# A change to a kernel

A Trainium2 kernel in raw Bass. Each change is traced through the code before it is run; then its result is given, and at the end why.

## The inputs

From the reference program:

~~~python
D_MODEL = 1024
BATCH = 1
SEQ = 512
DEPTH = 1
CHUNK = 64
EPS = 1e-6
FFN_DIM = 2816
GLA_HEADS = 4
GLA_DK = D_MODEL // 2
GLA_DV = D_MODEL
GLA_HK = GLA_DK // GLA_HEADS
GLA_HV = GLA_DV // GLA_HEADS
GLA_GK_RANK = 16
GLA_GATE_NORM = 16.0
SSM_D_INNER = 2 * D_MODEL
SSM_HEADDIM = 64
SSM_HEADS = SSM_D_INNER // SSM_HEADDIM
SSM_GROUPS = 8
SSM_HPG = SSM_HEADS // SSM_GROUPS
SSM_DSTATE = 128
SSM_CONV = 4
SSM_CONV_DIM = SSM_D_INNER + 2 * SSM_GROUPS * SSM_DSTATE
ATT_HEADS = 16
ATT_HD = D_MODEL // ATT_HEADS
ATT_W = ATT_HEADS * ATT_HD
ATT_LEFT_CHUNKS = 8
ATT_MAX_REL = 256
N_BRANCH = 3
IN_SIZES = (GLA_DK, GLA_DK, GLA_DV, GLA_DV, GLA_GK_RANK, SSM_D_INNER, SSM_CONV_DIM, SSM_HEADS, ATT_W, ATT_W, ATT_W, N_BRANCH * D_MODEL)
N_IN = sum(IN_SIZES)
kernel_name = 'hybrid_gla_ssd_chunkattn_macaron'
F32 = jnp.float32
~~~

The reference program's inputs, by name, type and shape:

~~~text
x: float32 [1, 512, 1024]
ffn1_norm: float32 [1, 1024]
ffn1_w_gate: float32 [1, 1024, 2816]
ffn1_w_up: float32 [1, 1024, 2816]
ffn1_w_down: float32 [1, 2816, 1024]
mix_norm: float32 [1, 1024]
w_in: float32 [1, 1024, 15408]
gla_w_gk: float32 [1, 16, 512]
gla_b_gk: float32 [1, 512]
gla_norm: float32 [1, 256]
ssm_conv_w: float32 [1, 4, 4096]
ssm_conv_b: float32 [1, 4096]
ssm_dt_bias: float32 [1, 32]
ssm_A_log: float32 [1, 32]
ssm_D: float32 [1, 32]
ssm_norm: float32 [1, 2048]
attn_rel_bias: float32 [1, 513, 16]
gate_bias: float32 [1, 3072]
w_branch_gla: float32 [1, 1024, 1024]
w_branch_ssm: float32 [1, 2048, 1024]
w_branch_attn: float32 [1, 1024, 1024]
w_out: float32 [1, 1024, 1024]
ffn2_norm: float32 [1, 1024]
ffn2_w_gate: float32 [1, 1024, 2816]
ffn2_w_up: float32 [1, 1024, 2816]
ffn2_w_down: float32 [1, 2816, 1024]
final_norm: float32 [1024]
~~~

## The kernel

This version passes the check below. Parts that the changes do not touch are left out, as marked.

~~~python
from contextlib import ExitStack
import numpy as np
import concourse.bass as bass
from concourse import mybir
F32 = mybir.dt.float32
F32R = mybir.dt.float32r
ALU = mybir.AluOpType
ACT = mybir.ActivationFunctionType
P = 128
T = 512
D = 1024
KT = D // P
FFN = 2816
FT = FFN // P
TT = T // P
# ... lines 16 to 18 left out
NG = 8
HPG = 4
HS = NG * HPG
# ... lines 22 to 27 left out
SLAB = 1024
RING = 3
# ... lines 30 to 53 left out
class At:
# ... lines 55 to 59 left out
    def value(self):
# ... lines 61 to 96 left out
def after(name, r, j=0):
    return PER[name] * (r + 1) + j + 1
def last(name, r):
    return PER[name] * (r + 1) + PER[name] if not isinstance(r, int) or r >= 0 else PER[name]
def build(nc, a, out):
    ctx = ExitStack()
    with ctx:
# ... lines 104 to 107 left out
        UH = sb("UH", [P, KT, T], F32R, r)
        UL = sb("UL", [P, KT, T], F32R, r)
# ... lines 110 to 116 left out
        WH = sb("WH", [P, RING, SLAB], F32R)
        WL = sb("WL", [P, RING, SLAB], F32R)
# ... lines 119 to 121 left out
        ones = sb("ones", [P, P])
        after_s = sb("after_s", [P, P])
        upto_t = sb("upto_t", [P, P])
# ... lines 125 to 129 left out
        rstd4 = sb("rstd4", [P, TT])
        SC = sb("SC", [P, 32, HS])
# ... lines 132 to 159 left out
        NH = sb("NH", [P, KT, T], F32R)
        NL = sb("NL", [P, KT, T], F32R)
# ... lines 162 to 164 left out
        XT = sb("XT", [P, 2, T], F32, w)
        BT = sb("BT", [P, T], F32, w)
        CT = sb("CT", [P, T], F32, w)
        CV = sb("CV", [P, 2, T], F32, w)
        TH = sb("TH", [P, 2, T], F32, w)
        ZS = sb("ZS", [P, TT, 256], F32, w)
# ... lines 171 to 177 left out
        un = sb("un", [P, KT, T], F32, prep)
# ... lines 179 to 182 left out
        MSL = sb("MSL", [P, 2 * T], F32R, prep)
# ... lines 184 to 223 left out
        AQ, AK = [None, None], [None, None]
# ... lines 225 to 230 left out
        PT = sb("PT", [P, 2, 2 * T], F32, w)
# ... lines 232 to 242 left out
        G = ctx.enter_context(nc.psum_tensor("G", [P, 3, T], F32))
        I01 = ctx.enter_context(nc.psum_tensor("I01", [P, 2 * T], F32))
        I2 = ctx.enter_context(nc.psum_tensor("I2", [P, T], F32))
        I34 = ctx.enter_context(nc.psum_tensor("I34", [P, 2 * T], F32))
        sems = {}
        def sem(name):
            sems[name] = ctx.enter_context(nc.semaphore(name))
            return sems[name]
        slab_landed = [sem(f"slab_landed{s}") for s in range(RING)]
        split_hi, split_lo, slab_done = sem("split_hi"), sem("split_lo"), sem("slab_done")
        g_free = [sem(f"g_free{s}") for s in range(3)]
        gate_scaled, gate_ready, gate_rms, hid_ready, hh_ready, hl_ready = (
            sem("gate_scaled"), sem("gate_ready"), sem("gate_rms"), sem("hid_ready"), sem("hh_ready"), sem("hl_ready"))
        h_updated, squared, acc_updated = sem("h_updated"), sem("squared"), sem("acc_updated")
        acc_clear = sem("acc_clear")
# ... lines 258 to 264 stand in the diff
        consts, half_bias, lr_ready = sem("consts"), sem("half_bias"), sem("lr_ready")
        m_sum, m_final, mh_ready, ml_ready = sem("m_sum"), sem("m_final"), sem("mh_ready"), sem("ml_ready")
        out_ready, stored = sem("out_ready"), sem("stored")
        dt_act, dt_dve, dt_pe, dt_pool = sem("dt_act"), sem("dt_dve"), sem("dt_pe"), sem("dt_pool")
        gk_act, gk_dve, gk_pe, gk_pool = sem("gk_act"), sem("gk_dve"), sem("gk_pe"), sem("gk_pool")
        bias_landed = [sem(f"bias_landed{s}") for s in range(2)]
        bias_masked = sem("bias_masked")
        taps, pool_squared = sem("taps"), sem("pool_squared")
        for group in ROUND.values():
            for name in group:
                sem(name)
        def inc(ins, name):
            return ins.then_inc(sems[name], 1)
        HID0, GATE0, RES0 = 2, 1, 2
        def update(c):
            bank, k = c % 2, c // 2 % 2
            return (I01, I34)[c // 4][:, bank * T + k * 256:bank * T + (k + 1) * 256]
# ... lines 282 to 294 left out
        def _(sp):
# ... lines 296 to 309 left out
            with sp.Fori(1, N_SLABS // RING) as i:
                for j in range(RING):
                    n = At(j, i, RING)
                    sp.wait_ge(split_lo, n.value - (RING - 1))
# ... lines 314 to 318 left out
        def _(pool):
            for name, k in ROUND["gpsimd"].items():
                pool.sem_inc(sems[name], k)
# ... lines 322 to 343 left out
            def norm(k):
                pool.wait_ge(norm_var, k + 1)
                nc.gpsimd.tensor_tensor(rstd4[:], var4[:], minus_half[:], ALU.pow).then_inc(norm_rstd, 1)
            def da_lo(g):
                pool.wait_ge(sems["intra_done"], last("intra_done", g - 1))
# ... lines 349 to 369 left out
            def da_split():
                da = SC[:, 0:4, :].rearrange("p j h -> p (j h)")
                pool.wait_ge(dt_dve, DA_READY)
                nc.gpsimd.tensor_copy(DAH[:], da).then_inc(dt_pool, 1)
                pool.wait_ge(dt_pool, 1)
                nc.gpsimd.tensor_copy(SC[:, 24:28, :].rearrange("p j h -> p (j h)"),
                                      DAH[:].bitcast(F32)).then_inc(dt_pool, 1)
                nc.gpsimd.tensor_tensor(SC[:, 28:32, :].rearrange("p j h -> p (j h)"), da, DAH[:].bitcast(F32),
                                        ALU.subtract).then_inc(dt_pool, 1)
            for m in range(POOL_SQUARES):
# ... lines 380 to 382 left out
                dst = sq_pool if m else acc_pool
                nc.gpsimd.tensor_tensor(dst[:], h[:, m, :], h[:, m, :], ALU.mult).then_inc(pool_squared, 1)
                if m:
                    pool.wait_ge(pool_squared, 2 * m)
                    nc.gpsimd.tensor_tensor(acc_pool[:], acc_pool[:], sq_pool[:], ALU.add).then_inc(pool_squared, 1)
            norm(0)
            pool.wait_ge(wgk_landed, 3 * 16)
            nc.gpsimd.tensor_copy(WGK[:], wgk_raw).then_inc(wgk_split, 1)
            pool.wait_ge(wgk_split, 1)
            nc.gpsimd.tensor_tensor(WGK[32:64, :], wgk_raw[32:64, :], WGK[32:64, :].bitcast(F32),
                                    ALU.subtract).then_inc(wgk_split, 1)
# ... lines 394 to 405 stand in the diff
                ssm(i)
            ssm(NG - 1)
            pool.wait_ge(sems["ssm_lo"], last("ssm_lo", NG - 1))
            nc.gpsimd.memset(RM[:], 1.0).then_inc(gk_pool, 1)
            pool.wait_ge(gk_pool, 1)
            nc.gpsimd.memset(RM[:].rearrange("p (c t) -> p c t", t=CH)[:, :, 0:1], 0.0).then_inc(gk_pool, 1)
# ... lines 412 to 414 left out
            pool.wait_ge(g_free[k_last.slot], k_last.read)
# ... lines 416 to 422 left out
        def _(pe):
            for name, k in ROUND["tensor"].items():
                pe.sem_inc(sems[name], k)
            mm = nc.tensor.matmul
            def need_slab(n):
                pe.wait_ge(split_lo, n.value + 1)
            def blocks(dst, n, k0, k1, RH, RL, begin, end):
                ins = None
                for which, (W, R) in enumerate(((WH, RH), (WH, RL), (WL, RH))):
                    for k in range(k0, k1):
                        ins = mm(dst, W[:, n.slot, (k - k0) * P:(k - k0 + 1) * P], R[:, k, :],
                                      start=begin and which == 0 and k == k0,
                                      stop=end and which == 2 and k == k1 - 1)
                return ins
            def fm(dst, n, RH, RL):
                need_slab(n)
                blocks(dst, n, 0, KT, RH, RL, True, True).then_inc(slab_done, 1)
            def fm_piece(dst, n, RH, RL, piece):
                if piece == 0:
                    need_slab(n)
                which, k0 = piece // 2, piece % 2 * 4
                W, R = ((WH, RH), (WH, RL), (WL, RH))[which]
                for k in range(k0, k0 + 4):
                    ins = mm(dst, W[:, n.slot, k * P:(k + 1) * P], R[:, k, :], start=piece == 0 and k == 0,
                             stop=piece == 5 and k == KT - 1)
                if piece == 5:
                    ins.then_inc(slab_done, 1)
            def fm_fresh(dst, n, stage, source=(UH, UL, uh_ready, ul_ready)):
                RH, RL, hi_ready, lo_ready = source
                need_slab(n)
                for k in range(KT):
                    pe.wait_ge(hi_ready, 8 * stage + k + 1)
                    mm(dst, WH[:, n.slot, k * P:(k + 1) * P], RH[:, k, :], start=k == 0, stop=False)
                    mm(dst, WL[:, n.slot, k * P:(k + 1) * P], RH[:, k, :], start=False, stop=False)
# ... lines 457 to 469 stand in the diff
                                 start=which == 0 and k == 0, stop=which == 2 and k == KT - 1)
                if j == TT - 1 and which == 2:
                    ins.then_inc(slab_done, 2)
            def bank_free(wn):
                pe.wait_ge(g_free[wn.slot], wn.free)
            def bank_read(wn):
                pe.wait_ge(g_free[wn.slot], wn.read)
            def norm_total(k):
# ... lines 478 to 481 left out
                for j in range(TT):
                    if k == 0:
                        mm(I2[:, j:j + 1], acc_pool[:, j * P:(j + 1) * P], ones[:, 0:1], start=True, stop=False)
                    ins = mm(I2[:, j:j + 1], acc[:, j * P:(j + 1) * P], ones[:, 0:1], start=k > 0, stop=True)
                ins.then_inc(norm_sums, 1)
            def norm_spread(k):
                pe.wait_ge(norm_diag, k + 1)
                mm(I34[:, 0:T], ones[:], diag[:].rearrange("p j t -> p (j t)"), start=True,
                   stop=True).then_inc(norm_bc, 1)
            def ffn(f):
# ... lines 492 to 509 left out
                with pe.Fori(0, KT // 2) as i:
                    for t in range(2):
                        pe.wait_ge(h_updated, 8 * (0, 2)[f] + 2 * i + t + 1)
                        for c, (k0, k1) in enumerate(DOWN_K):
# ... lines 514 to 516 left out
                            blocks(I01[:, t * T:(t + 1) * T], n, k0, k1, HH, HL, c == 0,
                                   c == 2).then_inc(slab_done, 1)
            def half(c):
                return slice(CH * (c % 2), CH * (c % 2) + CH)
            def dt_turn():
                bank_read(At(0))
                for j in range(TT):
                    ins = nc.tensor.transpose(I01[:, j * 32:(j + 1) * 32], dtv[LR_ROWS:P, j * P:(j + 1) * P],
                                              ident[LR_ROWS:P, LR_ROWS:P])
                ins.then_inc(dt_pe, 1)
# ... lines 527 to 538 stand in the diff
                pe.wait_ge(sems["ssm_lo"], last("ssm_lo", g - 1))
                pe.wait_ge(sems["cb_masked"], last("cb_masked", g - 1))
                for j in range(TT):
                    for f in range(2):
                        nc.tensor.transpose(I01[:, j * 256 + f * P:j * 256 + (f + 1) * P],
                                            XT[:, f, j * P:(j + 1) * P], ident[:])
                for j in range(TT):
                    ins = nc.tensor.transpose(I2[:, j * P:(j + 1) * P], BT[:, j * P:(j + 1) * P], ident[:])
# ... lines 547 to 552 stand in the diff
                    mm(dst, after_r[:], MSH[:, s * T:(s + 1) * T], start=True, stop=False)
                    ins = mm(dst, after_r[:], MSL[:, s * T:(s + 1) * T], start=False, stop=True)
                inc(ins, "seg_done")
            def ssm_cb_u(g):
                pe.wait_ge(sems["b_copied"], after("b_copied", g))
                for c in range(NCH):
                    ins = mm(I2[half(c), (c // 2) * CH:(c // 2 + 1) * CH], BT[:, c * CH:(c + 1) * CH],
# ... lines 560 to 564 left out
                for c in range(4):
                    ins = mm(update(c), BK[half(c), c // 2, :], XTE[half(c), c // 2, :],
# ... lines 567 to 569 left out
                for c in range(4, 7):
                    ins = mm(update(c), BK[half(c), c // 2, :], XTE[half(c), c // 2, :],
# ... lines 572 to 613 left out
            def output_half(n, wn, half_no):
# ... lines 615 to 617 left out
                blocks(G[:, wn.slot, :], n, half_no * KT, half_no * KT + KT, SH, SL, half_no == 0,
                       half_no == 1).then_inc(slab_done, 1)
            def output_part(n, wn, k0, k1, RH, RL, begin, end, block0=0):
                for which, (W, R) in enumerate(((WH, RH), (WH, RL), (WL, RH))):
                    for k in range(k0, k1):
                        b = block0 + k - k0
                        ins = mm(G[:, wn.slot, :], W[:, n.slot, b * P:(b + 1) * P], R[:, k, :],
                                 start=begin and which == 0 and k == k0, stop=end and which == 2 and k == k1 - 1)
                if end:
                    ins.then_inc(slab_done, 1)
            ffn(0)
            fm_fresh(G[:, 0, :], At(N_SMALL), 1)
# ... lines 630 to 632 left out
            for piece in range(6):
                fm_piece(G[:, wn.slot, :], n, UH, UL, piece)
                if piece == 2:
                    norm_spread(1)
            bank_free(wn + 1)
            fm(G[:, (wn + 1).slot, :], n + 1, UH, UL)
            dt_turn()
            for t in (2, 3):
                bank_free(wn + t)
# ... lines 642 to 654 stand in the diff
                    0: lambda: ssm_turn(i), 1: lambda: ssm_cb_u(i), 3: lambda: (ssm_inter(i), ssm_intra()),
                    7: lambda: turn_back(Y, I01, ("ssm_scaled", "ssm_scaled_act"), i, "ssm_turned")})
            g = NG - 1
            n, wn = At(N_MERGE1), At(W_MERGE1)
            output(n, wn, NH, NL)
            ssm_turn(g)
# ... lines 661 to 664 left out
            output(n + 2, wn + 2, NH, NL)
            output_half(n + 3, wn + 3, 0)
            turn_back(Y, I01, ("ssm_scaled", "ssm_scaled_act"), g, "ssm_turned")
# ... lines 668 to 672 left out
            for hd in range(HG):
                dst = (I01[:, 0:T], I01[:, T:], I34[:, 0:T], I34[:, T:])[hd]
                ins = mm(dst, WGK[:, hd * P:(hd + 1) * P], LR[:], start=True, stop=True)
# ... lines 676 to 758 left out
            def att_pv(q, f):
# ... lines 760 to 764 left out
                for b in range(TT):
                    for e in range(2):
                        src = PT2[:, e, :] if b == 2 else PT[:, e, PT_OFF[b]:PT_OFF[b] + (TT - b) * P]
# ... lines 768 to 832 left out
        def _(act):
            for name, k in ROUND["scalar"].items():
                act.sem_inc(sems[name], k)
            act.sem_inc(squared, POOL_SQUARES)
            for bank in range(3):
                act.sem_inc(g_free[bank], 1)
            act.preload_act_table_set("silu_and_others")
            A = nc.scalar.activation
            def hi(n):
                if isinstance(n.value, int) and n.value >= N_SLABS:
                    return
                act.wait_ge(slab_landed[n.slot], 16 * n.turn + 16)
                if n.k >= RING:
                    act.wait_ge(slab_done, n.value - RING + 1)
                nc.scalar.copy(WH[:, n.slot, :], RAW[:, n.slot, :]).then_inc(split_hi, 1)
            def raw_hi(m, stage):
# ... lines 849 to 853 left out
                A(UH[:, bass.ds(m, 1), :].rearrange("p a t -> p (a t)"), h[:, bass.ds(m, 1), :].rearrange("p a t -> p (a t)"),
                  ACT.Copy, scale=cst[:, bass.ds((C_N1, C_NM, C_N2)[k] + m, 1)]).then_inc(uh_ready, 1)
            def square(m, k, slot, wait=True):
# ... lines 857 to 860 left out
                A(sq[:, slot, :], h[:, bass.ds(m, 1), :].rearrange("p a t -> p (a t)"), ACT.Square).then_inc(squared, 1)
# ... lines 862 to 866 left out
            def ffn(f):
                n0, nd = (N_FFN1, N_DOWN1) if f == 0 else (N_FFN2, N_DOWN2)
                act.preload_act_table_set("silu_and_others")
                def tile(ft, n, t):
# ... lines 871 to 873 left out
                    A(hid[:, t, :], hid[:, t, :], ACT.Silu).then_inc(gate_ready, 1)
# ... lines 875 to 895 left out
                for m in (KT - 2, KT - 1):
                    down(m, At(nd + 3 * m), m % 2)
            def dt_exp():
                act.wait_ge(dt_dve, DT_ABS)
                A(dtw[:, 2, :], dtw[:, 1, :], ACT.Exp, scale=-1.0).then_inc(dt_act, 1)
                A(minus_a[:], cst[:, C_ALOG:C_ALOG + HS], ACT.Exp).then_inc(dt_act, 1)
# ... lines 902 to 910 stand in the diff
                if raw:
                    act.wait_ge(g_free[wn.slot], wn.read)
                else:
                    act.wait_ge(slab_done, n.value + 1)
                act.wait_ge(sems["conv_const"], after("conv_const", p))
                act.wait_ge(sems["conv_done"], after("conv_done", p, t - 2))
                inc(A(CV[:, t % 2, :], raw_x(t) if raw else G[:, wn.slot, :], ACT.Identity,
                      bias=gconv[:, 5 * t + 4:5 * t + 5], scale=gconv[:, 5 * t + 3:5 * t + 4]), "conv_begun")
                if weights and not raw:
                    hi(n + 3)
            def conv_tanh(p, t, wn):
                if isinstance(p, int):
                    act.wait_ge(raw_taps, t + 1)
# ... lines 924 to 929 stand in the diff
                for s in range(2):
                    inc(A(TH[:, s, :], G[:, (wn + s).slot, :], ACT.Tanh, scale=0.5), "z_tanh")
                hi(n + 3)
            def ssm_copy_exp(g, n=None):
                act.wait_ge(sems["xb_turned"], after("xb_turned", g))
                act.wait_ge(sems["ssm_y"], last("ssm_y", g - 1))
                act.wait_ge(sems["group_norm"], after("group_norm", g))
                for rr in range(HPG):
                    ins = A(XD[:, :, rr * CH:(rr + 1) * CH],
                            I01[:].rearrange("p (j c) -> p j c", j=TT)[:, :, rr * CH:(rr + 1) * CH], ACT.Copy,
                            scale=ggrp[:, 2 + rr:3 + rr])
                inc(ins, "x_copied")
                act.wait_ge(sems["u_done"], last("u_done", g - 1))
                inc(nc.scalar.copy(BK[:].rearrange("p j c -> p (j c)"), I2[:]), "b_copied")
# ... lines 944 to 946 left out
                inc(A(M[:].rearrange("p j r t -> p (j r t)"), I34[:], ACT.Exp), "decay_exp")
            def squares(src, dump, dst, name, g, scale=1.0):
# ... lines 949 to 959 left out
            def evict_hi(src, dstH, k0, scale, turned, g, name):
                act.wait_ge(sems[turned], last(turned, g))
                for f in range(2):
                    inc(A(dstH[:, bass.ds(k0 + f, 1), :].rearrange("p a t -> p (a t)"), src[:, f * T:(f + 1) * T],
                          ACT.Copy, scale=scale[f]), name)
            ssm_norm_cols = [ggrp[:, f:f + 1] for f in range(2)]
            gla_norm_cols = [cst[:, C_GN + f:C_GN + f + 1] for f in range(2)]
            def gate_tanh(wn, slot, n, col):
                act.wait_ge(slab_done, n.value + 1)
                A(gate_th[:, slot, :], G[:, wn.slot, :], ACT.Tanh, bias=half_gate_bias[:, bass.ds(col, 1)],
                  scale=0.5).then_inc(g_free[wn.slot], 1)
# ... lines 971 to 974 left out
            hi(At(1))
            for m in range(POOL_SQUARES, KT):
                square(m, 0, m % 2)
            hi(At(2))
            ffn(0)
            act.preload_act_table_set("exp_and_others")
# ... lines 981 to 987 stand in the diff
            hi(At(N_SMALL + 5))
            act.wait_ge(half_bias, 1)
            def ssm_first():
                n, wn = At(N_SSM), At(W_SSM)
                conv_begin(0, 1, n + 1, wn + 1)
# ... lines 993 to 1008 stand in the diff
                    if t == 0:
                        ssm_copy_exp(inner, n + 3)
                    if t == 3:
                        ssm_squares(inner)
                    conv_tanh(p, t, wn + t)
                ssm_scale(inner)
                z_tanh(p, n + 4, wn + 4)
                evict_hi(I01, SH, 2 * inner, ssm_norm_cols, "ssm_turned", inner, "ssm_hi")
# ... lines 1017 to 1034 left out
            for hd in range(HG):
                act.wait_ge(gk_dve, 2 * (hd + 1))
                A(EX[:, hd, :], EX[:, hd, :], ACT.Exp, scale=-1.0).then_inc(gk_act, 1)
                act.wait_ge(gk_act, 2 * hd + 1)
                A(EX[:, hd, :], EX[:, hd, :], ACT.Ln, bias=1.0).then_inc(gk_act, 1)
            act.preload_act_table_set("exp_and_others")
            with act.Fori(0, 2) as i:
                for t in range(3):
                    n, wn = At(N_MERGE1 + 6 + 3 * t, i, 9), At(W_MERGE1 + 4 + 2 * t, i, 6)
                    used = wn + (-3)
                    act.wait_ge(g_free[used.slot], used.read)
# ... lines 1046 to 1057 left out
            def gla_proj(p, n, wn, inner):
                act.wait_ge(slab_done, n.value + 1)
                act.wait_ge(sems["gla_qt"], last("gla_qt", p - 1))
                nc.scalar.copy(QR[:], G[:, wn.slot, :]).then_inc(g_free[wn.slot], 1)
# ... lines 1062 to 1066 left out
                act.wait_ge(slab_done, n.value + 3)
                act.wait_ge(sems["gla_o_done"], last("gla_o_done", p - 1))
                for s in range(2):
                    nc.scalar.copy(GV[:, 2 * s:2 * s + 2, :].rearrange("p j c -> p (j c)"),
                                   G[:, (wn + 1 + s).slot, :]).then_inc(g_free[(wn + 1 + s).slot], 1)
# ... lines 1072 to 1075 left out
                act.wait_ge(slab_done, n.value + 4)
                hi(n + 6)
                act.wait_ge(slab_done, n.value + 6)
# ... lines 1079 to 1097 left out
            def att_out(q, t, n, wn):
                act.wait_ge(slab_done, n.value + t + 1)
                par, kind, f = q % 2, t % 2, t // 2
                act.wait_ge(sems["att_pv"], last("att_pv", q - 2) if q >= 2 else PER["att_pv"])
                dst = (AQ, AK)[kind][par][:, f, :]
# ... lines 1103 to 1106 left out
                ins.then_inc(g_free[(wn + t).slot], 1)
            def att_v(q, n, wn):
                act.wait_ge(slab_done, n.value + 6)
                act.wait_ge(sems["att_pv"], last("att_pv", q - 1))
                for s in range(2):
                    nc.scalar.copy(AV[s][:].rearrange("p j c -> p (j c)"),
                                   G[:, (wn + 4 + s).slot, :]).then_inc(g_free[(wn + 4 + s).slot], 1)
# ... lines 1114 to 1146 left out
            def merge2_part(nt, kind, n, wn, ahead=True):
# ... lines 1148 to 1151 left out
                if kind == 3:
                    act.wait_ge(m_final, nt + 1)
                    A(MH[:, bass.ds(nt, 1), :].rearrange("p a t -> p (a t)"),
                      merged[:, bass.ds(nt, 1), :].rearrange("p a t -> p (a t)"), ACT.Copy,
                      scale=0.5).then_inc(mh_ready, 1)
# ... lines 1157 to 1199 left out
        def _(dve):
            for name, k in ROUND["vector"].items():
                dve.sem_inc(sems[name], k)
            dve.sem_inc(hid_ready, HID0)
            dve.sem_inc(gate_scaled, GATE0)
            dve.sem_inc(h_updated, RES0)
            dve.sem_inc(acc_updated, RES0 + POOL_SQUARES)
# ... lines 1207 to 1209 left out
            def lo(n):
                if isinstance(n.value, int) and n.value >= N_SLABS:
                    return
                dve.wait_ge(split_hi, n.value + 1)
                V.tensor_tensor(WL[:, n.slot, :], RAW[:, n.slot, :], WH[:, n.slot, :].bitcast(F32),
                                ALU.subtract).then_inc(split_lo, 1)
            def accumulate(m, k, slot):
                dve.wait_ge(squared, 8 * k + m + 1)
                dve.wait_ge(acc_updated, RES0 + 8 * k + m)
                V.tensor_tensor(acc[:], acc[:], sq[:, slot, :], ALU.add).then_inc(acc_updated, 1)
# ... lines 1220 to 1222 left out
            def raw_lo(m, stage):
                dve.wait_ge(uh_ready, 8 * stage + m + 1)
                col = (C_N1, C_NM, None, C_N2)[stage]
                V.scalar_tensor_tensor(tile_of(UL, m), tile_of(h, m), cst[:, bass.ds(col + m, 1)],
                                       tile_of(UH, m).bitcast(F32), ALU.mult, ALU.subtract).then_inc(ul_ready, 1)
            def norm_rms(k):
                dve.wait_ge(norm_sums, k + 1)
                V.tensor_scalar(var4[:], I2[:, 0:TT], 1.0 / D, EPS, ALU.mult, ALU.add).then_inc(norm_var, 1)
                dve.wait_ge(norm_rstd, k + 1)
                V.tensor_tensor(diag[:], ident[:].unsqueeze(1).to_broadcast([P, TT, P]), bc(rstd4[:], P),
                                ALU.mult).then_inc(norm_diag, 1)
            def take_rms(k):
                dve.wait_ge(norm_bc, k + 1)
                V.tensor_copy(rms[:], I34[:, 0:T]).then_inc(rms_ready, 1)
                dve.wait_ge(rms_ready, k + 1)
            def residual(m, k, n, bank, scale):
                dve.wait_ge(slab_done, n.value + 1)
                V.scalar_tensor_tensor(tile_of(h, m), I01[:, bank * T:(bank + 1) * T], scale, tile_of(h, m),
                                       ALU.mult, ALU.add).then_inc(h_updated, 1)
            def ffn(f):
                n0, nd = (N_FFN1, N_DOWN1) if f == 0 else (N_FFN2, N_DOWN2)
                def tile(ft, n, t):
# ... lines 1245 to 1248 left out
                    dve.wait_ge(slab_done, n.value + 1)
                    V.tensor_tensor(hid[:, t, :], G[:, n.slot, :], rms[:], ALU.mult).then_inc(gate_scaled, 1)
# ... lines 1251 to 1253 left out
                    dve.wait_ge(slab_done, n.value + 2)
# ... lines 1255 to 1257 left out
                    V.tensor_tensor(tile_of(HL, ft), hid[:, t, :], tile_of(HH, ft).bitcast(F32),
                                    ALU.subtract).then_inc(hl_ready, 1)
# ... lines 1260 to 1279 left out
            def dt_logits():
                v, size = dtw[:, 0, :], dtw[:, 1, :]
                dve.wait_ge(dt_pe, 1)
                V.tensor_tensor(v.rearrange("p (j h) -> p j h", h=HS),
                                I01[:, 0:128].rearrange("p (j h) -> p j h", h=HS),
                                over_tiles(cst[:, C_DTB:C_DTB + HS]), ALU.add).then_inc(dt_dve, 1)
                dve.wait_ge(dt_dve, 1)
                V.scalar_tensor_tensor(size, v, -1.0, v, ALU.mult, ALU.max).then_inc(dt_dve, 1)
            def dt_reciprocal():
                dve.wait_ge(dt_act, 1)
                V.tensor_scalar(dtw[:, 3, :], dtw[:, 2, :], 2.0, None, ALU.add).then_inc(dt_dve, 1)
                dve.wait_ge(dt_dve, 3)
                V.reciprocal(dtw[:, 5, :], dtw[:, 3, :]).then_inc(dt_dve, 1)
            def dt_softplus():
                v, low, e, s, z2, z = (dtw[:, k, :] for k in range(6))
                dt = SC[:, 4:8, :].rearrange("p j h -> p (j h)")
                step = [4]
                def link(ins):
                    step[0] += 1
                    ins.then_inc(dt_dve, 1)
                    dve.wait_ge(dt_dve, step[0])
                link(V.tensor_tensor(z, e, z, ALU.mult))
                link(V.tensor_tensor(z2, z, z, ALU.mult))
                link(V.tensor_scalar(s, z2, 1.0 / 17, None, ALU.mult))
                for odd in (15, 13, 11, 9, 7, 5, 3):
                    link(V.scalar_tensor_tensor(s, s, 1.0 / odd, z2, ALU.add, ALU.mult))
                link(V.scalar_tensor_tensor(s, s, 1.0, z, ALU.add, ALU.mult))
                link(V.tensor_scalar(low, v, 0.0, None, ALU.max))
                link(V.scalar_tensor_tensor(dt, s, 2.0, low, ALU.mult, ALU.add))
                dve.wait_ge(dt_act, 2)
                link(V.scalar_tensor_tensor(SC[:, 0:4, :], SC[:, 4:8, :], -1.0, over_tiles(minus_a[:]),
                                            ALU.mult, ALU.mult))
                assert step[0] == DA_READY, step
            def dt_to_end():
                dve.wait_ge(dt_act, 6)
                te = SC[:, 8:12, :].rearrange("p j h -> p (j h)")
                V.tensor_tensor(te, te, SC[:, 4:8, :].rearrange("p j h -> p (j h)"), ALU.mult).then_inc(dt_dve, 1)
                V.memset(SS[:, 0, :], 0.0).then_inc(dt_dve, 1)
                dve.wait_ge(dt_dve, DA_READY + 2)
            def raw_evict(t, n, wn):
                dve.wait_ge(slab_done, n.value + 1)
                V.tensor_tensor(raw_x(t), G[:, wn.slot, :], rms[:], ALU.mult).then_inc(g_free[wn.slot], 1)
            def norm_mixer():
# ... lines 1323 to 1341 stand in the diff
                dve.wait_ge(sems["conv_const"], after("conv_const", p))
            def group_scalars(g):
                inc(V.tensor_copy(gsc[:], SC[:, :, bass.ds(HPG * g, HPG)]), "group_const")
                dve.wait_ge(sems["group_const"], after("group_const", g))
            def da_hi(g):
                dve.wait_ge(sems["seg_done"], after("seg_done", g - 1))
                inc(V.tensor_tensor(MSH[:].rearrange("p (j r t) -> p j r t", j=TT, t=CH),
                                    bc(SC[:, 24:28, bass.ds(HPG * g, HPG)], CH), causal_all, ALU.mult), "da_hi_masked")
# ... lines 1350 to 1355 left out
            def conv_taps(p, t, n, wn, taps_back=(1, 2, 3)):
                raw = isinstance(p, int)
                cv, src = CV[:, t % 2, :], raw_x(t) if raw else G[:, wn.slot, :]
                dve.wait_ge(sems["conv_begun"], after("conv_begun", p, t))
                for back in taps_back:
                    ins = V.scalar_tensor_tensor(cv[:, back:T], src[:, 0:T - back],
                                                 gconv[:, 5 * t + 3 - back:5 * t + 4 - back], cv[:, back:T],
                                                 ALU.mult, ALU.add)
                    if back < 3:
                        ins.then_inc(taps, 1)
                        taps_n[0] += 1
                        dve.wait_ge(taps, taps_base[0] + taps_n[0])
                if back == 3:
                    ins.then_inc(raw_taps if raw else g_free[wn.slot], 1)
            def conv_silu(p, t):
                dve.wait_ge(sems["conv_tanh"], after("conv_tanh", p, t))
                if t < 3:
                    dve.wait_ge(sems["cb_done" if t == 2 else "xb_turned"],
                                last("cb_done" if t == 2 else "xb_turned", p - 1))
                else:
                    dve.wait_ge(sems["inter_done"], last("inter_done", p - 1))
                dst = (XT[:, 0, :], XT[:, 1, :], BT[:], CT[:])[t]
                inc(V.scalar_tensor_tensor(dst, TH[:, t % 2, :], 1.0, CV[:, t % 2, :], ALU.add, ALU.mult), "conv_done")
            def z_silu(p, wn):
                for s in range(2):
                    dve.wait_ge(sems["z_tanh"], after("z_tanh", p, s))
                    V.scalar_tensor_tensor(ZS[:, 2 * s:2 * s + 2, :].rearrange("p j c -> p (j c)"), TH[:, s, :], 1.0,
                                           G[:, (wn + s).slot, :], ALU.add,
                                           ALU.mult).then_inc(g_free[(wn + s).slot], 1)
# ... lines 1385 to 1392 left out
                dve.wait_ge(sems["intra_done"], last("intra_done", g - 1))
# ... lines 1394 to 1428 left out
                dve.wait_ge(sems["intra_done"], after("intra_done", g))
# ... lines 1430 to 1444 left out
            def take_output(wn, gate_wn, n, slot, nt):
                dve.wait_ge(g_free[gate_wn.slot], gate_wn.read)
                dve.wait_ge(slab_done, n.value + 1)
                dst = gate_th[:, slot, :] if nt is None else tile_of(merged, nt)
                V.scalar_tensor_tensor(dst, gate_th[:, slot, :], 1.0, G[:, wn.slot, :],
                                       ALU.add, ALU.mult).then_inc(g_free[wn.slot], 1)
            def merge2_part(nt, kind, n, wn, gate_wn):
                if kind in (1, 3):
                    take_output(wn, gate_wn, n, kind // 2, None)
                    dve.wait_ge(g_free[wn.slot], wn.read)
                    if kind == 3:
                        dve.wait_ge(m_sum, nt + 1)
                    V.tensor_tensor(tile_of(merged, nt), tile_of(merged, nt), gate_th[:, kind // 2, :],
                                    ALU.add).then_inc(m_final if kind == 3 else m_sum, 1)
                if kind == 3:
                    dve.wait_ge(mh_ready, nt + 1)
                    V.scalar_tensor_tensor(tile_of(ML, nt), tile_of(merged, nt), 0.5, tile_of(MH, nt).bitcast(F32),
                                           ALU.mult, ALU.subtract).then_inc(ml_ready, 1)
# ... lines 1463 to 1475 left out
            for m in range(POOL_SQUARES, KT):
                accumulate(m, 0, m % 2)
            lo(At(2))
            dve.wait_ge(consts, N_CONSTS)
            ffn(0)
# ... lines 1481 to 1512 stand in the diff
                for t in range(4):
                    conv_taps(p, t, n + t, wn + t)
                    if t == 0:
                        ssm_x(inner)
                    lo(n + t + 3)
# ... lines 1518 to 1520 left out
                    conv_silu(p, t)
                    if t == 2:
                        ssm_y(inner)
                da_hi(p)
                ssm_scale(inner)
                z_silu(p, wn + 4)
                lo(n + 7)
                evict_lo(I01, SH, SL, 2 * inner, ssm_norm_cols, "ssm_hi", inner, "ssm_lo")
                group_scalars(p)
# ... lines 1530 to 1555 left out
            for hd in range(HG):
                src = (I01[:, 0:T], I01[:, T:], I34[:, 0:T], I34[:, T:])[hd]
                V.tensor_scalar(BB[:, hd, :], src, cst[:, C_GB + hd:C_GB + hd + 1], None, ALU.add).then_inc(gk_dve, 1)
# ... lines 1559 to 1571 left out
            for hd in range(HG):
                dve.wait_ge(gk_act, 2 * hd + 2)
                V.scalar_tensor_tensor(TB[:, hd % 2, :], BB[:, hd, :], 0.0, EX[:, hd, :], ALU.min,
                                       ALU.subtract).then_inc(gk_dve, 1)
                k += 1
                dve.wait_ge(gk_dve, k)
                V.tensor_tensor_scan(BB[:, hd, :], RM[:], TB[:, hd % 2, :], 0.0, ALU.mult, ALU.add).then_inc(gk_dve, 1)
# ... lines 1579 to 1583 left out
            def gla_proj(p, n, wn, inner):
# ... lines 1585 to 1592 left out
                dve.wait_ge(g_free[wn.slot], wn.read)
# ... lines 1594 to 1601 left out
                dve.wait_ge(slab_done, n.value + 4)
                dve.wait_ge(sems["gla_kt_turned"], last("gla_kt_turned", p - 1))
                inc(V.tensor_tensor(KH[:], G[:, (wn + 3).slot, :], EX[:, 1, :], ALU.mult), "gla_kh")
                V.tensor_tensor(KT_[:], G[:, (wn + 3).slot, :], EX[:, 3, :], ALU.mult).then_inc(g_free[(wn + 3).slot], 1)
                lo(n + 6)
                dve.wait_ge(sems["gla_o_ready"], last("gla_o_ready", p - 1))
                for s in range(2):
                    dve.wait_ge(sems["gla_r_tanh"], after("gla_r_tanh", p, s))
                    V.scalar_tensor_tensor(GR[:, 2 * s:2 * s + 2, :].rearrange("p j c -> p (j c)"), GTH[:, s, :], 1.0,
                                           G[:, (wn + 4 + s).slot, :], ALU.add,
                                           ALU.mult).then_inc(g_free[(wn + 4 + s).slot], 1)
# ... lines 1613 to 1637 left out
            def att_score(q, f, e):
# ... lines 1639 to 1643 left out
                for i in (3, 2, 0, 1):
                    o, wd = P_OFF[i], (i + 1) * P
                    inc(V.tensor_tensor_reduce(out=PR[:, e, o:o + wd], in0=head_psum(e, o, wd), in1=bias[:, e, T - wd:T],
                                               scale=1.0, scalar=-3.0e38, op0=ALU.add, op1=ALU.max,
# ... lines 1648 to 1723 left out
DA_SPLIT = 3
# ... lines 1725 to 1727 left out
PT_OFF = {0: 0, 1: 512, 3: 896, 2: 1024}
# ... lines 1729 to 1814 left out
~~~

## The check

Each version is built for the chip and then run in the instruction-level simulator with its race detector on. The run must end, and the outputs must be finite and agree with the reference within bounds. A version can fail by a data race, a semaphore race, a deadlock, NaN or inf, wrong values, a read of memory that it has not written, or a refusal by the build. The simulator fills memory that was never written with NaN and refuses most reads of bytes that still belong to an earlier tile. The race detector takes semaphore waits and drains, with what follows from them, as order. Queue order serves between TensorE's matmuls and transposes, except in the row-tile case below; on another engine it does not order a compute instruction's write after an earlier compute instruction's read, whatever the distance. It also counts as data races, when nothing orders them, two engines on one PSUM bank and 32-partition quadrant, reads included; two matmuls from different row tiles of one tiling mode into one bank and quadrant; and two Pool instructions in which different Q7 cores both read or both write the same 16 partitions, the cores being counted from each operand's start partition. A wait on an engine's compute instruction covers its earlier compute instructions. Most reads of SBUF or PSUM bytes last written under another tensor's name are refused, padding included.

## Change 1, to the kernel above

~~~diff
--- before.py
+++ after.py
@@ -258,7 +258,8 @@
         norm_sums, norm_var, norm_rstd, norm_diag, norm_bc = (
             sem("norm_sums"), sem("norm_var"), sem("norm_rstd"), sem("norm_diag"), sem("norm_bc"))
         ut_ready, uh_ready, ul_ready = sem("ut_ready"), sem("uh_ready"), sem("ul_ready")
-        rms_ready, raw_taps = sem("rms_ready"), sem("raw_taps")
+        rms_ready, raw_taps, z_scaled, z_gated = (
+            sem("rms_ready"), sem("raw_taps"), sem("z_scaled"), sem("z_gated"))
         x_landed = [sem(f"x_landed{s}") for s in range(KT // 2)]
         cst_landed, wgk_landed, wgk_split, lr_split = (
             sem("cst_landed"), sem("wgk_landed"), sem("wgk_split"), sem("lr_split"))
@@ -394,12 +395,9 @@
             pool.wait_ge(wgk_split, 2)
             ffn(0)
             norm(1)
-            for m in range(KT):
-                pool.wait_ge(uh_ready, 16 + m + 1)
-                nc.gpsimd.tensor_tensor(NL[:, m, :], un[:, m, :], NH[:, m, :].bitcast(F32),
-                                        ALU.subtract).then_inc(ul_ready, 1)
             da_split()
             pool.wait_ge(dt_pool, DA_SPLIT)
+            pool.wait_ge(ul_ready, 24)
             da_lo(0)
             with pool.Fori(0, NG - 1) as i:
                 da_lo(i + 1)
@@ -457,13 +455,13 @@
                     pe.wait_ge(lo_ready, 8 * stage + k + 1)
                     ins = mm(dst, WH[:, n.slot, k * P:(k + 1) * P], RL[:, k, :], start=False, stop=k == KT - 1)
                 ins.then_inc(slab_done, 1)
-            def tm_tile(n, wn, j, thirds=range(3)):
+            def tm_tile(n, wn, j, thirds=range(3), source=(NH, NL)):
                 if j == 0 and thirds[0] == 0:
                     need_slab(n)
                     need_slab(n + 1)
                 dst = G[:, (wn + j // 2).slot, (j % 2) * 256:(j % 2 + 1) * 256]
                 for which in thirds:
-                    U, W = ((NH, WH), (NL, WH), (NH, WL))[which]
+                    U, W = ((source[0], WH), (source[1], WH), (source[0], WL))[which]
                     for k in range(KT):
                         ins = mm(dst, U[:, k, j * P:(j + 1) * P],
                                  W[:, (n + k // 4).slot, (k % 4) * 256:(k % 4 + 1) * 256],
@@ -527,12 +525,11 @@
             def dt_sums():
                 pe.wait_ge(dt_dve, DA_READY)
                 da = SC[:, 0:4, :].rearrange("p j h -> p (j h)")
-                mm(I01[:, T:T + 128], upto_t[:], da, start=True, stop=True)
-                mm(I01[:, T + 128:T + 256], after_s[:], da, start=True, stop=True)
+                mm(I34[:, 0:128], upto_t[:], da, start=True, stop=True)
+                mm(I34[:, 128:256], after_s[:], da, start=True, stop=True)
                 for c in range(NCH):
-                    dst = I2[:, 32 * (c // 2):32 * (c // 2) + 32] if c % 2 else \
-                        I01[:, T + 256 + 16 * c:T + 288 + 16 * c]
-                    ins = mm(dst, ones[half(c), :], SC[half(c), c // 2, :], start=True, stop=True)
+                    o = (T if c % 2 else 256) + 32 * (c // 2)
+                    ins = mm(I34[:, o:o + 32], ones[half(c), :], SC[half(c), c // 2, :], start=True, stop=True)
                 ins.then_inc(dt_pe, 1)
             def ssm_turn(g):
                 pe.wait_ge(sems["conv_done"], last("conv_done", g))
@@ -547,6 +544,7 @@
                 inc(ins, "xb_turned")
                 pe.wait_ge(sems["da_hi_masked"], last("da_hi_masked", g))
                 pe.wait_ge(sems["da_lo_masked"], last("da_lo_masked", g))
+                pe.wait_ge(dt_act, 6)
                 pe.wait_ge(sems["ssm_y"], after("ssm_y", g - 1, 0))
                 for s in range(2):
                     dst = I34[:, s * T:(s + 1) * T]
@@ -642,13 +640,11 @@
                 fm(G[:, (wn + t).slot, :], n + t, UH, UL)
             bank_free(wn + 4)
             bank_free(wn + 5)
+            for j in range(TT):
+                tm_tile(n + 4, wn + 4, j, source=(UH, UL))
+            dt_sums()
             pe.wait_ge(uh_ready, 24)
             pe.wait_ge(ul_ready, 24)
-            for j in range(TT):
-                tm_tile(n + 4, wn + 4, j)
-                if j == 2:
-                    dt_sums()
-            pe.wait_ge(dt_act, 6)
             SSM_KINDS = ("fm", "fm", "fm", "fm", "tm")
             with pe.Fori(0, NG - 1) as i:
                 project(At(N_SSM + 6, i, 6), At(W_SSM + 6, i, 6), SSM_KINDS, {
@@ -902,9 +898,9 @@
             def decay_exps():
                 act.wait_ge(dt_pe, 2)
                 flat = SC[:].rearrange("p r h -> p (r h)")
-                A(flat[:, 12 * HS:16 * HS], I01[:, T:T + 128], ACT.Exp).then_inc(dt_act, 1)
-                A(flat[:, 8 * HS:12 * HS], I01[:, T + 128:T + 256], ACT.Exp).then_inc(dt_act, 1)
-                for odd, src in enumerate((I01[:, T + 256:T + 384], I2[:, 0:128])):
+                A(flat[:, 12 * HS:16 * HS], I34[:, 0:128], ACT.Exp).then_inc(dt_act, 1)
+                A(flat[:, 8 * HS:12 * HS], I34[:, 128:256], ACT.Exp).then_inc(dt_act, 1)
+                for odd, src in enumerate((I34[:, 256:384], I34[:, T:T + 128])):
                     A(SC[:, 16 + odd:24:2, :], src.rearrange("p (c h) -> p c h", h=HS), ACT.Exp).then_inc(dt_act, 1)
             def conv_begin(p, t, n, wn, weights=True):
                 raw = isinstance(p, int)
@@ -924,6 +920,16 @@
                 else:
                     act.wait_ge(g_free[wn.slot], wn.read)
                 inc(A(TH[:, t % 2, :], CV[:, t % 2, :], ACT.Tanh), "conv_tanh")
+            def raw_z(n, wn):
+                act.wait_ge(slab_done, n.value + 2)
+                act.wait_ge(norm_rstd, 2)
+                for j in range(TT):
+                    bank = (wn + j // 2).slot
+                    ins = A(ZS[:, j, :], G[:, bank, (j % 2) * 256:(j % 2 + 1) * 256], ACT.Copy, scale=rstd4[:, j:j + 1])
+                    ins.then_inc(z_scaled, 1)
+                    if j % 2:
+                        act.wait_ge(z_scaled, j + 1)
+                        act.sem_inc(g_free[bank], 1)
             def z_tanh(p, n, wn):
                 act.wait_ge(slab_done, n.value + 2)
                 act.wait_ge(sems["conv_done"], last("conv_done", p))
@@ -981,7 +987,7 @@
             hi(At(N_SMALL + 3))
             hi(At(N_SMALL + 4))
             for m in range(KT):
-                if m == 5:
+                if m == 2:
                     conv_begin(0, 0, At(N_SSM), At(W_SSM))
                 act.wait_ge(ut_ready, m + 1)
                 nc.scalar.copy(NH[:, m, :], un[:, m, :]).then_inc(uh_ready, 1)
@@ -993,16 +999,22 @@
                 dt_exp()
                 conv_tanh(0, 0, wn)
                 hi(n + 5)
+                hi(n + 6)
                 conv_begin(0, 2, n + 2, wn + 2)
                 conv_tanh(0, 1, wn + 1)
-                hi(n + 6)
                 conv_begin(0, 3, n + 3, wn + 3)
+                raw_z(n + 4, wn + 4)
+                hi(n + 7)
+                decay_exps()
+                conv_tanh(0, 2, wn + 2)
+                hi(n + 8)
+                conv_tanh(0, 3, wn + 3)
+                act.wait_ge(sems["conv_done"], last("conv_done", 0))
+                for s in range(2):
+                    act.wait_ge(z_scaled, 2 * s + 2)
+                    inc(A(TH[:, s, :], ZS[:, 2 * s:2 * s + 2, :].rearrange("p j c -> p (j c)"), ACT.Tanh, scale=0.5),
+                        "z_tanh")
                 nc.scalar.copy(LR[:], dtv[0:LR_ROWS, :]).then_inc(lr_split, 1)
-                conv_tanh(0, 2, wn + 2)
-                conv_tanh(0, 3, wn + 3)
-                decay_exps()
-                z_tanh(0, n + 4, wn + 4)
-                hi(n + 8)
             def ssm_round(p, n, wn, inner):
                 for t in range(4):
                     conv_begin(p, t, n + t, wn + t, t > 0)
@@ -1323,19 +1335,38 @@
                 def scaled(m):
                     V.scalar_tensor_tensor(un[:, m, :], h[:, m, :], cst[:, C_NM + m:C_NM + m + 1], rms[:],
                                            ALU.mult, ALU.mult).then_inc(ut_ready, 1)
+                def scaled_lo(m):
+                    dve.wait_ge(uh_ready, 16 + m + 1)
+                    V.tensor_tensor(NL[:, m, :], un[:, m, :], NH[:, m, :].bitcast(F32),
+                                    ALU.subtract).then_inc(ul_ready, 1)
                 n, wn = At(N_SSM), At(W_SSM)
                 norm_rms(1)
                 lo(At(N_SMALL + 3))
                 conv_consts(0)
                 take_rms(1)
                 V.tensor_tensor(dtv[:], G[:, 0, :], rms[:], ALU.mult).then_inc(g_free[0], 1)
-                for m in range(4):
+                for m in range(2):
                     scaled(m)
                 raw_evict(0, n, wn)
-                for m in range(4, KT):
+                for m in range(2, KT):
                     scaled(m)
                 lo(At(N_SMALL + 4))
                 raw_evict(1, n + 1, wn + 1)
+                dt_logits()
+                for m in range(4):
+                    scaled_lo(m)
+                conv_taps(0, 0, n, wn)
+                raw_evict(2, n + 2, wn + 2)
+                lo(n + 4)
+                lo(n + 5)
+                dt_reciprocal()
+                conv_silu(0, 0)
+                conv_taps(0, 1, n + 1, wn + 1)
+                raw_evict(3, n + 3, wn + 3)
+                lo(n + 6)
+                dt_softplus()
+                for m in range(4, KT):
+                    scaled_lo(m)
             def conv_consts(p):
                 dve.wait_ge(sems["conv_begun"], last("conv_begun", p - 1))
                 inc(V.tensor_scalar(gconv[:], cst[:, bass.ds(C_CONV + 20 * p, 20)], 0.5, None, ALU.mult), "conv_const")
@@ -1481,32 +1512,24 @@
             norm_mixer()
             def ssm_first():
                 n, wn = At(N_SSM), At(W_SSM)
-                dt_logits()
-                conv_taps(0, 0, n, wn)
-                lo(n + 4)
-                dt_reciprocal()
-                raw_evict(2, n + 2, wn + 2)
-                lo(n + 5)
-                conv_silu(0, 0)
-                conv_taps(0, 1, n + 1, wn + 1)
-                raw_evict(3, n + 3, wn + 3)
-                dt_softplus()
                 conv_silu(0, 1)
                 conv_taps(0, 2, n + 2, wn + 2)
-                lo(n + 6)
                 conv_silu(0, 2)
+                dve.wait_ge(dt_pool, DA_SPLIT)
+                da_hi(0)
+                lo(n + 7)
                 conv_taps(0, 3, n + 3, wn + 3)
                 conv_silu(0, 3)
+                dt_to_end()
+                group_scalars(0)
+                lo(n + 8)
+                for s in range(2):
+                    z = ZS[:, 2 * s:2 * s + 2, :].rearrange("p j c -> p (j c)")
+                    dve.wait_ge(sems["z_tanh"], after("z_tanh", 0, s))
+                    V.scalar_tensor_tensor(z, TH[:, s, :], 1.0, z, ALU.add, ALU.mult).then_inc(z_gated, 1)
                 dve.wait_ge(lr_split, 1)
                 V.tensor_tensor(LR[64:LR_ROWS, :], dtv[64:LR_ROWS, :], LR[64:LR_ROWS, :].bitcast(F32),
                                 ALU.subtract).then_inc(lr_ready, 1)
-                dt_to_end()
-                dve.wait_ge(dt_pool, DA_SPLIT)
-                da_hi(0)
-                group_scalars(0)
-                z_silu(0, wn + 4)
-                lo(n + 7)
-                lo(n + 8)
             def ssm_round(p, n, wn, inner):
                 conv_consts(p)
                 group_norm(inner)
~~~

### Trace

1. Hunks in order.
- Semaphores: `z_scaled` and `z_gated` are added.
- Pool: the NL loop goes; `pool.wait_ge(ul_ready, 24)` now stands after `da_split()`.
- `tm_tile` gains `source`.
- `dt_sums` moves from I01 bank 1 and I2 to both banks of I34.
- `ssm_turn` gains a `dt_act` 6 wait.
- PE main: the first z projection reads UH, UL; `dt_sums` follows it; the NH/NL waits come after.
- ACT: `decay_exps` reads I34; new `raw_z` (G, rstd4, ZS, `g_free`); the first `conv_begin` comes at m == 2; `ssm_first` is reordered.
- DVE: `scaled_lo` writes NL; `norm_mixer` takes over part of `ssm_first`; `da_hi(0)` comes earlier; z is gated in place in ZS.

2. Is the z arithmetic still right? UH + UL at stage 1 is h times the C_NM column, without rms. `tm_tile` puts tokens on partitions, so tile j needs a per-partition factor. `norm_total` sums token j*128+p into I2 column j, and Pool writes `rstd4` by pow, so `scale=rstd4[:, j:j + 1]` is that factor. `act.wait_ge(norm_rstd, 2)` is the second norm. The tanh then sees scaled z, and the gate is (tanh + 1) * z, as in `z_silu`. UH/UL need no new wait: PE already passed `hi_ready` and `lo_ready` for 8 + k + 1, k up to 7, in `fm_fresh(..., 1)`. The values hold.

3. Counts of `ul_ready`. Stages 0 and 1 give 16 from DVE's `raw_lo`; `scaled_lo` adds 8, giving 24. PE and Pool wait for 24, and only DVE increments it here. `scaled_lo(m)` waits `uh_ready` 16+m+1; ACT copied NH[m] after `ut_ready` m+1, so un and NH are ordered before the read.

4. Could `un` be overwritten before `scaled_lo(4..7)`, since `un` and MSL share the `prep` argument and the layout lines are left out? MSL is written by Pool's `da_lo(0)`, after `ul_ready` 24. `da_hi(0)` on DVE writes MSH later on the same engine, where queue order is not enough. Between them `conv_taps(0, 2)` waits on `taps` increments of later DVE instructions, which covers the reads. ZS is now written early by `raw_z`, but ACT first passes `conv_begin(0, 3)`, which waits for `conv_done` of tile 1; that `conv_silu(0, 1)` follows `scaled_lo(7)` on DVE. Any overlap with un is therefore ordered. DAH is written before `ul_ready` 24; its place and that of `raw_x` and `dtv` are in left-out lines, so nothing is concluded from them.

5. PSUM of `dt_sums`. c=0: o=256, bank 0, rows 0–63. c=1: o=512, bank 1, rows 64–127. c=2: o=288. c=7: o=512+96=608, bank 1. Even chunks stay in bank 0 and odd ones in bank 1, so the two row tiles never share a bank. The upto and after products fill columns 0–255 of bank 0 with full rows, the same mix as the old I01 bank 1. Nothing accumulates, so `start=True` clearing bits (the Trainium skill's PSUM page: it clears the bank's bits, not its data) loses nothing. `decay_exps` reads 0:128, 128:256, 256:384 and 512:640, which match.

6. Who else uses I34? `norm_spread(1)` wrote bank 0 and `take_rms(1)` read it on DVE. `dt_sums` waits `dt_dve` DA_READY, later on DVE, so that read is covered. After ACT reads, the next PE write is the segment product in `ssm_turn`, now behind `dt_act` 6 (two from `dt_exp`, four from `decay_exps`). I01 bank 0, read by `dt_logits`, is overwritten in `ssm_turn` after PE has passed DA_READY. That closes both.

7. `g_free` for z. Formerly `z_silu` gave one increment per bank. Now j=1 waits `z_scaled` 2 and increments bank wn+4; j=3 waits 4 and increments wn+5. One each, after both reads of each bank complete. `raw_z` first waits `slab_done` n+6, after PE passed `bank_free` of both, so the earlier turn's increment is ordered before. No two increments compete.

8. Slab order. With N_SMALL+5 as n+4, ACT calls `hi` for n+4, n+5, n+6, n+7 (formerly inside `z_tanh`), n+8; DVE calls `lo` for n+4, n+5, n+6 in `norm_mixer`, then n+7, n+8. Each once, ascending. `hi(n+6)` needs slab n+3 done, which needs no z. `hi(n+7)` needs z done and follows `raw_z`.

9. Deadlock walk. DVE: `scaled(0..1)`, `raw_evict(0)`; this frees ACT's `conv_begin(0, 0)` at m == 2, which waits for that eviction and `conv_const`. `scaled(2..7)` needs nothing from ACT. `dt_logits` needs `dt_turn`, after fm n+1 and dtv, both done. `scaled_lo(0..3)` needs the NH copies, free to run. `conv_taps(0, 0)` gives `raw_taps` 1, then `raw_evict(2)`. `lo(n+4)` needs ACT after the NH loop. `lo(n+5)` needs `conv_begin(0, 1)` (raw_evict(1) done), `dt_exp` (DT_ABS done) and `conv_tanh(0, 0)` (raw_taps 1 done). `conv_silu(0, 0)`, `conv_taps(0, 1)`, `raw_evict(3)` and `lo(n+6)` follow. `dt_softplus` needs `dt_act` 2, given.

10. The walk's second half. ACT `conv_begin(0, 3)` waits `conv_silu(0, 1)`, the first line of DVE's `ssm_first`, which waits `conv_tanh(0, 1)`, earlier on ACT. `raw_z` waits for PE z, which needs evictions 1 and 2 and `lo(n+5)`. `decay_exps` needs `dt_sums`, which needs DA_READY, issued before. DVE's `dt_pool` wait needs `da_split` alone. `lo(n+7)` precedes `conv_taps(0, 3)`; its `hi(n+7)` is before `conv_tanh(0, 2)`. The tanh of z waits for all four `conv_done`; DVE gives the fourth before `dt_to_end`. No cycle.

11. Same-engine orders. `dt_softplus` reads the reciprocal without waiting for step 4, but `conv_taps(0, 1)` between them waits on later `taps`. TH is rewritten after `conv_done` of all tiles. The in-place ZS gate waits `z_tanh`, after both the scaled write and the tanh read. `z_gated` has no waiter; `conv_consts(p)` opens the next round and waits for its own `conv_const` increment, covering the gated ZS writes for later readers. `da_hi(0)` and `group_scalars(0)` follow `dt_pool` DA_SPLIT; `dt_to_end` follows `dt_act` 6 and ends with its own wait before `group_scalars`.

12. Legality: Copy with a [P, 1] scale and PSUM input is a form that ACT takes; Tanh, Copy and Exp fit the loaded set; no buffer grows; GpSimd touches no PSUM.

13. Nothing found fails. The riskiest new access is the early ZS write by `raw_z`, closed against un by `conv_begin(0, 3)`'s `conv_done` wait; what remains is the unseen placement of `raw_x`, `dtv` and DAH against ZS, MSH and un. The forecast is a pass.

Verdict before the run: it passes the check (chance of passing: 81 in 100).

### Result

The version passed the check. It also gave the right result on a Trainium2 chip.

## Why change 1 passed

A near version failed with a data race:

~~~text
RaceCondition: Single-core race (core 0)
WRITE(MSL) without proper synchronization with prior op READ(un) which is DVE instruction #231, but this WRITE is only synchronized with DVE instructions through #230.
Prior Instruction I-7666 : DVE TensorTensor wait:S[uh_ready]>=21 out=[dt.float32r@NL_set+2048:[[4096, 128], [1, 512]]] in=[dt.float32@un_set+2048:[[4096, 128], [1, 512]], dt.float32@NH_set+2048:[[4096, 128], [1, 512]]] op=AluOpType.subtract  update:S[ul_ready]++1
[cut]
~~~

From that version to this one:

~~~diff
--- before.py
+++ after.py
@@ -398,4 +398,5 @@
             da_split()
             pool.wait_ge(dt_pool, DA_SPLIT)
+            pool.wait_ge(ul_ready, 24)
             da_lo(0)
             with pool.Fori(0, NG - 1) as i:
~~~

The change removes Pool's NL loop and gives DVE the work through `scaled_lo`, which reads `un[:, m, :]` and increments `ul_ready`. With that loop gone, Pool no longer reads `un` itself, nor does it follow the NL work in its own stream. Later in Pool's stream comes `da_lo(0)`, whose MSL store lies on `un`'s bytes, as the near version's message shows: WRITE(MSL) against READ(un).

In the near version Pool reached `da_lo(0)` after `da_split()` and `pool.wait_ge(dt_pool, DA_SPLIT)`. `da_split` waits for `dt_dve` at DA_READY, the end of `dt_softplus`, but the loop `for m in range(4, KT): scaled_lo(m)` stands after `dt_softplus()`. The message agrees: the write is synchronized with DVE only through #230, and the read is #231, a subtract waiting for `uh_ready` 21, which is 16 + 4 + 1, so m = 4.

`pool.wait_ge(ul_ready, 24)` closes it. Stages 0 and 1 give 16 and `scaled_lo` gives 8, so 24 is reached only when all eight reads are done. The rule, from the check's text and the message, is that an overwrite on another engine needs a wait that covers the earlier read.

The trace in hindsight. The forecast was right. Step 4 decided it: it asked whether MSL could overwrite `un` before `scaled_lo(4..7)` and closed that with Pool's wait for `ul_ready` 24, while step 3 recounted the 24 as 16 plus 8. The near version's message confirms the overlap that step 4 could only suppose from the `prep` argument.

Step 13 ranked the early ZS write by `raw_z` as the riskiest access; the one shown to break without its wait is `da_lo(0)`'s write to MSL.

Step 4 left open where DAH, `raw_x` and `dtv` lie, in left-out lines; the pass shows no race there in the simulator.

To carry over. When a loop that reads a buffer moves to another engine, check that the old engine's next write to bytes sharing that buffer's space waits for the last moved read, not merely for an earlier point in the new engine's stream.
